# A change to a kernel

A Trainium2 kernel in Tile. Each change is traced through the code before it is run; then its result is given, and at the end why.

## The inputs

From the reference program:

~~~python
D_MODEL = 1024
BATCH = 1
SEQ = 512
DEPTH = 2
EPS = 1e-6
DA_HEADS = 8
DA_QK_DIM = 64
DA_V_DIM = 2 * DA_QK_DIM
DA_WIDTH = DA_HEADS * DA_V_DIM
Q_BLOCK = 128
ML_HEADS = 4
ML_QK_DIM = 128
ML_V_DIM = 256
ML_WIDTH = ML_HEADS * ML_V_DIM
ML_CHUNK = 128
CONV_WIDTH = 4
SG_GROUPS = 8
SG_CHUNK = 128
SG_WIDTH = 2 * D_MODEL
SG_GROUP_DIM = SG_WIDTH // SG_GROUPS
EVEN_SIZES = (
    DA_HEADS * 2 * DA_QK_DIM,
    DA_HEADS * 2 * DA_QK_DIM,
    DA_WIDTH,
    DA_WIDTH,
    2 * ML_HEADS * ML_QK_DIM,
    ML_WIDTH,
    ML_HEADS,
    ML_HEADS,
    ML_WIDTH,
    ML_WIDTH,
)
EVEN_IN = sum(EVEN_SIZES)
ODD_SIZES = (SG_WIDTH, SG_WIDTH, SG_WIDTH)
ODD_IN = sum(ODD_SIZES)
kernel_name = "hybrid_diffattn_mlstm_gmlp_block"
_drawn_inputs = setup_inputs
def setup_inputs(seed: int = 0) -> dict:
    key = jax.random.key(seed)
    ks = jax.random.split(key, 24)
    f32 = jnp.float32
    def nrm(k, shape, scale):
        return jax.random.normal(k, shape, f32) * scale
    def gain(k, n):
        return 1.0 + 0.05 * jax.random.normal(k, (n,), f32)
    return {
        "x": nrm(ks[0], (BATCH, SEQ, D_MODEL), 1.0),
        "l0_pre_g": gain(ks[1], D_MODEL),
        "l0_w_in": nrm(ks[2], (D_MODEL, EVEN_IN), D_MODEL ** -0.5),
        "l0_b_igate": nrm(ks[3], (ML_HEADS,), 0.1),
        "l0_b_fgate": 3.0 + nrm(ks[4], (ML_HEADS,), 0.5),
        "l0_conv_w": nrm(ks[5], (CONV_WIDTH, 2 * ML_HEADS * ML_QK_DIM), CONV_WIDTH ** -0.5),
        "l0_conv_b": nrm(ks[6], (2 * ML_HEADS * ML_QK_DIM,), 0.02),
        "l0_lambda_q1": nrm(ks[7], (DA_QK_DIM,), 0.1),
        "l0_lambda_k1": nrm(ks[8], (DA_QK_DIM,), 0.1),
        "l0_lambda_q2": nrm(ks[9], (DA_QK_DIM,), 0.1),
        "l0_lambda_k2": nrm(ks[10], (DA_QK_DIM,), 0.1),
        "l0_da_head_g": gain(ks[11], DA_V_DIM),
        "l0_ml_head_g": gain(ks[12], ML_V_DIM),
        "l0_w_out": nrm(ks[13], (DA_WIDTH + ML_WIDTH, D_MODEL), (DA_WIDTH + ML_WIDTH) ** -0.5),
        "l0_post_g": gain(ks[14], D_MODEL),
        "l1_pre_g": gain(ks[15], D_MODEL),
        "l1_w_in": nrm(ks[16], (D_MODEL, ODD_IN), D_MODEL ** -0.5),
        "l1_sg_norm_g": gain(ks[17], SG_WIDTH),
        "l1_w_spatial": nrm(ks[18], (SG_GROUPS, SG_CHUNK, SG_CHUNK), SG_CHUNK ** -0.5),
        "l1_b_spatial": 1.0 + nrm(ks[19], (SG_GROUPS, SG_CHUNK), 0.1),
        "l1_w_out": nrm(ks[20], (SG_WIDTH, D_MODEL), SG_WIDTH ** -0.5),
        "l1_post_g": gain(ks[21], D_MODEL),
    }
def setup_inputs(seed=0):
    import zlib
    import numpy as np
    out = dict(_drawn_inputs(seed))
    spreads = {}
    factors = {'l0_b_igate': 64.0,
     'l0_conv_b': 4.158,
     'l0_lambda_k1': 22.8,
     'l0_lambda_q2': 24.028,
     'l0_lambda_k2': 41.591,
     'l1_sg_norm_g': 3.481,
     'l0_lambda_q1': 8.0}
    for name, (base, spread) in spreads.items():
        noise = np.random.default_rng([zlib.crc32(name.encode()), seed]).standard_normal(out[name].shape)
        drawn = base * np.exp(spread * noise) if base else spread * noise
        out[name] = __import__('jax').numpy.asarray(drawn.astype(out[name].dtype))
    for name, factor in factors.items():
        out[name] = (out[name] * factor).astype(out[name].dtype)
    return out
~~~

## The kernel

This version passes the check below. Parts that the changes do not touch are left out, as marked.

~~~python
from concourse import bass as _bass
from concourse import mybir as _my
from concourse.masks import make_identity
F32 = _my.dt.float32
F32R = _my.dt.float32r
BF16 = _my.dt.bfloat16
AF = _my.ActivationFunctionType
ALU = _my.AluOpType
AX = _my.AxisListType
P = 128
T = 512
NT = T // P
# ... lines 13 to 43 left out
def hybrid_kernel(tc, x, pre_g0, w_in0, b_ig, b_fg, conv_w, conv_b, lq1, lk1, lq2, lk2,
# ... lines 45 to 51 left out
    with ExitStack() as ctx:
        big = ctx.enter_context(tc.tile_pool(name="big", bufs=1))
        wk = ctx.enter_context(tc.tile_pool(name="wk", bufs=1))
        ps = ctx.enter_context(tc.tile_pool(name="ps", bufs=1, space=PSUM))
        dr = ctx.enter_context(tc.tile_pool(name="dr", bufs=1, space=_bass.MemoryType.DRAM))
        def slot(tag, name, dtype=F32, shape=(P, 4, 512)):
            return big.tile(list(shape), dtype, name=name, tag=tag)
# ... lines 59 to 66 left out
        nc.gpsimd.affine_select(out=tri, in_=tri, pattern=[[-1, P]], compare_op=ALU.is_ge,
                                fill=NEG, base=0, channel_multiplier=1)
# ... lines 69 to 72 left out
        def rstd_of(dst, ssum, n, k):
            nc.vector.tensor_scalar(dst, ssum, 1.0 / n, EPS, ALU.mult, ALU.add)
            nc.gpsimd.tensor_tensor(dst, dst, mhalf[:, :k], ALU.pow)
        rows = wk.tile([P, P], F32, name="rows", tag="sz", bufs=2)
        v8 = lambda a, k: a.rearrange("(k p) -> k p", k=k)
        q8 = slot("Q8", "q8")
        gb0 = q8[:, 0:2, :].rearrange("p a b -> p (a b)")
        p8 = slot("P8", "p8")
# ... lines 81 to 87 left out
        xs = [slot("B0", "x01"), slot("B1", "x23")]
        raw0 = [slot("A0", "raw03"), slot("A1", "raw47")]
# ... lines 90 to 110 left out
        warm = wk.tile([P, 512], BF16, name="warm", tag="sz", bufs=2)
        nc.vector.memset(warm, 0.0)
        wps = pst("t", "wps")
        def warm_up(n):
            for _ in range(n):
# ... lines 116 to 142 left out
        groups = []
        STREAM = ([(u, n) for u, (_, _, ks) in enumerate(UNITS) for n in range(len(ks))]
                  + [(len(UNITS) + g, n) for g in range(len(GROUPS)) for n in range(28)])
        on_pool, h_on_dve = set(), H_DVE
        pieces = {}
        state = {"next": 0, "raw": None, "unit": 0, "pair": None}
        def load_raw(u, n):
# ... lines 150 to 153 left out
            raw = wk.tile([P, 2, 512], F32, name=f"raw{u}_{n}", tag="raw", bufs=3)
# ... lines 155 to 157 left out
        def new_pair(nm):
            return [wk.tile([P, 2, 512], F32R, name=f"{w}{nm}", tag=w, bufs=WB // 2)
                    for w in ("wh", "wl")]
        def split_next():
# ... lines 162 to 165 left out
            if u >= len(UNITS):
                if n % 2 == 0:
                    groups[u - len(UNITS)].item(n // 2)
# ... lines 169 to 172 left out
            if n % 2 == 0:
                state["pair"] = new_pair(f"{u}_{n}")
# ... lines 175 to 179 left out
            eng = nc.gpsimd if (u, n) in on_pool else nc.vector
            eng.tensor_tensor(wl, raw[:, n % 2, :], wh, ALU.subtract)
            pieces[u, n] = (wh, wl)
        def need(g):
            while state["next"] < min(g, len(STREAM)):
                split_next()
        clock = {"t": 0, "due": [], "next": 0, "quiet": False}
        bg = []
        def later(dt, fn, soft=False):
            clock["due"].append((clock["t"] + dt, fn, soft))
# ... lines 190 to 199 left out
        class Unit:
            def __init__(self, kind, ah, al):
# ... lines 202 to 205 left out
                self.base = STREAM.index((self.u, 0))
                self.outs = None
            def mm(self, i, n, ms=(0, 1, 2)):
                need(self.base + n + 1)
                if self.outs is None:
                    self.outs = [ps.tile([P, 512], F32, name=f"pj{self.u}_{m}", tag="pj", bufs=4)
# ... lines 212 to 225 left out
        def project(kind, ah, al, consumer, tail=2, quiet=None, before_tail=None):
            un = Unit(kind, ah, al)
            nk = len(un.ks)
            for n in range(0, nk - tail, 2):
                for i in range(4):
                    un.mm(i, n)
                    un.mm(i, n + 1)
                    if i % 2 == 0:
                        need(min(un.base + n + AHEAD + i // 2, un.base + max(n + AHEAD, nk) + 9))
            if quiet is not None:
                for i in range(4):
                    clock["quiet"] = i >= QS
                    un.mm(i, nk - 2)
                    if i % 2 == 0:
                        need(un.base + nk - 2 + AHEAD + i // 2)
# ... lines 241 to 243 left out
            if before_tail is not None:
                before_tail()
            for i in range(4):
                for n in range(nk - tail, nk):
                    un.mm(i, n)
                    if tail > 2:
                        need(un.base + nk - tail + 8 + (i > 1) + (n - nk + tail if i == 3 else 0))
                if tail == 2 and i % 2 == 0:
                    need(un.base + nk - 2 + AHEAD + i // 2)
                consumer(i, un.outs[i])
            clock["quiet"] = False
        def norm_transpose(i, xns, hT, lT, hf, nm):
            b = pst("s", f"xnT{i}{hf}_{nm}")
# ... lines 257 to 259 left out
            src = b[:].rearrange("p (k t) -> p k t", k=4)
            nc.scalar.copy(o_h, src)
            nc.vector.tensor_tensor(lT[hf][:, :, i * P:(i + 1) * P], src, o_h, ALU.subtract)
        def sumsq(dst, src, n=512):
            junk = wk.tile([P, 1024], BF16, name="junk", tag="junk", bufs=1)
            nc.scalar.activation(junk[:, :n], src, AF.Square, accum_out=dst)
        hT = [slot(f"H{k}", f"hT{k}", F32R) for k in range(2)]
        lT = [slot(f"H{k + 2}", f"lT{k}", F32R) for k in range(2)]
# ... lines 268 to 288 left out
        def scale0(i, rs, xn=None, hfs=(0, 1)):
            if xn is None:
# ... lines 291 to 297 left out
        def new_mv(p):
            t = slot(f"W{p}", f"mv{p}", F32, (P, 4, 2, 258))
# ... lines 300 to 314 left out
        need(1)
# ... lines 316 to 318 left out
        need(2)
# ... lines 320 to 322 left out
        need(4)
# ... lines 324 to 329 left out
        need(5)
        un0.mm(1, 0)
        norm_transpose(0, xns[0], hT, lT, 1, 0)
        need(6)
# ... lines 334 to 336 left out
        need(7)
        un0.mm(1, 3)
        need(8)
# ... lines 340 to 356 left out
        need(un0.base + 9)
        for i in (2, 3):
            for n in range(8):
# ... lines 360 to 364 left out
                if i == 3:
                    need(un0.base + 8 + n - 1)
            c0_(i, un0.outs[i])
        other_cols()
        N0 = slot("N0", "n0misc", F32, (P, 2048))
# ... lines 370 to 374 left out
        lv = wk.tile([P, 4, 64], F32, name="lv", tag="sz", bufs=2)
# ... lines 376 to 381 left out
        nMb = slot("B0", "nMb")
# ... lines 383 to 388 left out
        def gates():
            wifs = wk.tile([P, 8, 16], F32R, name="wifs")
            nc.scalar.copy(wifs[:, :, 0:8], wif)
            nc.vector.tensor_tensor(wifs[:, :, 8:16], wif, wifs[:, :, 0:8], ALU.subtract)
# ... lines 393 to 408 left out
            for dst, o in ((gi, 0), (xf, 4)):
                nc.vector.tensor_tensor(dst[:].rearrange("p (c h) -> p c h", c=4),
# ... lines 411 to 429 left out
            nc.vector.scalar_tensor_tensor(lf, xf, 0.0, acc, ALU.min, ALU.subtract)
            ldot = st(2, "ldot")
            for n in range(2):
                nc.vector.tensor_tensor(lv[:, 2 * n, :], lv[:, 2 * n, :], lv[:, 2 * n + 1, :],
                                        ALU.mult)
                nc.vector.tensor_reduce(ldot[:, n:n + 1], lv[:, 2 * n, :], axis=AX.X, op=ALU.add)
            nc.scalar.activation(ldot, ldot, AF.Exp)
            nc.vector.tensor_scalar(nlam, ldot[:, 1:2], ldot[:, 0:1], -LAM_INIT, ALU.subtract, ALU.add)
# ... lines 438 to 445 left out
            nc.vector.tensor_tensor(rr, igr, bcum, ALU.subtract)
# ... lines 447 to 471 left out
            nc.vector.tensor_tensor(decay, mpb[:, 0:16], mpb[:, 16:32], ALU.subtract)
            nc.scalar.activation(decay, decay, AF.Exp)
            nc.vector.tensor_scalar(negM, cm, mpb[:16, 32:33], -1.0, ALU.max, ALU.mult)
            nc.vector.tensor_tensor(lenm, negM, bcum, ALU.subtract)
# ... lines 476 to 485 left out
            nc.vector.tensor_tensor(wcol, rcol, mpb[:, 16:32], ALU.subtract)
# ... lines 487 to 499 left out
        mq = slot("M0", "mq")
        mk = slot("M1", "mk")
        xp = slot("W1", "xp", F32, (P, 4, 516))
# ... lines 503 to 505 left out
        def conv(dst, blk0):
            for i in range(4):
# ... lines 508 to 513 left out
                nc.scalar.activation(dst[:, i, :], t, AF.Silu, bias=col(C_CB + b))
# ... lines 515 to 533 left out
        def ml_a(c, h):
# ... lines 535 to 538 left out
            nm = nMb[:, c, h * P:(h + 1) * P]
# ... lines 540 to 542 left out
            nc.vector.tensor_scalar(mt[:, 0, :], nm, rcol[:, j:j + 1], 0.0,
                                    ALU.add, ALU.min)
            nc.scalar.activation(mt[:, 0, :], mt[:, 0, :], AF.Exp)
            nc.gpsimd.affine_select(out=mt[:, 1, :], in_=mt[:, 0, :], pattern=[[1, P]],
                                    compare_op=ALU.is_ge, fill=0.0, base=0, channel_multiplier=-1)
            if c > 0:
                nc.scalar.activation(mt[:, 2, :], nm, AF.Exp, bias=mpb[:, j:j + 1])
# ... lines 550 to 589 left out
        def copy_consumer(dst, scale=None):
            def f(i, o):
                if scale is None:
                    nc.scalar.copy(dst[:, i, :], o)
                else:
                    nc.scalar.activation(dst[:, i, :], o, AF.Copy, scale=scale)
            return f
        def da_v(p):
            dv[p] = slot(("V0", "M0")[p], f"dv{p}")
            project("nat", ah0, al0, copy_consumer(dv[p]))
        LO, HI = slice(0, 64), slice(64, 128)
        def da_k(p, tags):
            def f(i, o):
                if i == 0:
                    if p == 1:
                        drain(ga0)
                    dk[p] = [slot(t, f"{n}{p}", F32R) for t, n in zip(tags, ("ka", "kb", "kla", "klb"))]
# ... lines 607 to 611 left out
                nc.vector.tensor_tensor(kla[LO, i, :], o[LO, :], ka[LO, i, :], ALU.subtract)
                nc.vector.tensor_tensor(klb[HI, i, :], o[HI, :], kb[HI, i, :], ALU.subtract)
# ... lines 614 to 616 left out
        def da_q(p, tags):
            qa, qb = (slot(t, f"{n}{p}", F32R) for t, n in zip(tags, ("qa", "qb")))
            dq[p] = (qa, qb)
            def f(i, o):
                nc.scalar.activation(qa[LO, i, :], o[LO, :], AF.Copy, scale=0.125)
                nc.scalar.activation(qb[HI, i, :], o[HI, :], AF.Copy, scale=0.125)
                nc.vector.scalar_tensor_tensor(qa[HI, i, :], o[LO, :], 0.125, qa[LO, i, :],
                                               ALU.mult, ALU.subtract)
                nc.vector.scalar_tensor_tensor(qb[LO, i, :], o[HI, :], 0.125, qb[HI, i, :],
                                               ALU.mult, ALU.subtract)
            project("tr", ah0, al0, f)
        def att_a(p, h, i):
            nk = (i + 1) * P
            nm = f"{p}{h}{i}"
            if i == 3:
                r0s[p, h] = wk.tile([P, 4], F32, name=f"r0{p}{h}", tag="r0", bufs=3)
            sm = st(4, f"sm{nm}")
            nmx = st(2, f"nm{nm}")
            pr = half("p")
            n2 = max(nk, 256)
            for c in range(2):
                s = pst("s", f"sc{nm}{c}")
# ... lines 639 to 644 left out
                nc.vector.reduce_max(nmx[:, c:c + 1], s[:, :nk], axis=AX.X, negate=True)
                nc.scalar.activation(pr[:, c, :nk], s[:, :nk], AF.Exp, bias=nmx[:, c:c + 1],
                                     accum_out=sm[:, c:c + 1])
            return pr, sm, nk, r0s[p, h][:, i:i + 1]
        def att_a2(pr, sm, nk, r0):
# ... lines 650 to 653 left out
            nc.vector.scalar_tensor_tensor(pr[:, 0, :nk], pr[:, 1, :nk], sm[:, 3:4], pr[:, 0, :nk],
                                           ALU.mult, ALU.add)
        def att_b(p, h, i, pr):
            nk = (i + 1) * P
            nm = f"{p}{h}{i}"
            tp = pst("t", f"at{nm}")
            for kb in range(i + 1):
                nc.tensor.transpose(tp[:, kb * P:(kb + 1) * P], pr[:, 0, kb * P:(kb + 1) * P], ident)
# ... lines 662 to 673 left out
        def head_norm(p, h):
# ... lines 675 to 680 left out
            nc.vector.tensor_reduce(am, od, axis=AX.X, op=ALU.max, apply_absolute_value=True)
# ... lines 682 to 705 left out
        def attention(p):
            items = [(h, i) for h in range(4) for i in (3, 2, 1, 0)]
            pr, aT, todo = {}, {}, set()
            def second(n):
                if n in todo:
                    todo.remove(n)
                    att_a2(*pr[n])
            for n in range(len(items) + 3):
                if 0 <= n - 3 < len(items):
                    att_c(p, *items[n - 3], aT.pop(n - 3))
                    if items[n - 3][1] == 0:
                        g = head_norm(p, items[n - 3][0])
                        next(g)
                        for dt in HN:
                            later(dt, lambda g=g: next(g), SOFT)
                if 0 <= n - 2 < len(items):
                    second(n - 2)
                    aT[n - 2] = att_b(p, *items[n - 2], pr.pop(n - 2)[0])
                if n < len(items):
                    pr[n] = att_a(p, *items[n])
                    todo.add(n)
                    later(3, lambda n=n: second(n))
                yield ATT[p][items[n][1]] if n < len(items) else 4
        yh, yl = {}, {}
        def transpose_y(e, srcs, g, dst_h, dst_l):
# ... lines 731 to 734 left out
            nc.vector.scalar_tensor_tensor(dst_l, b, g, dst_h, ALU.mult, ALU.subtract)
        def da_z(p, slots):
            def f(i, o):
                sz = wk.tile([P, 512], F32, name=f"dz{p}{i}", tag="sz", bufs=2)
                nc.scalar.activation(sz, o, AF.Silu)
                nc.gpsimd.tensor_tensor(dv[p][:, i, :], dv[p][:, i, :], sz, ALU.mult)
            project("nat", ah0, al0, f, quiet=AF.Silu)
            def g():
                yield YW
                yh[p] = slot(slots[0], f"yh{p}", F32R)
                yl[p] = slot(slots[1], f"yl{p}", F32R)
# ... lines 746 to 751 left out
        def ml_o(p):
            ss = wk.tile([P, 4, 2], F32, name=f"mss{p}")
            def f(i, o):
                sz = wk.tile([P, 512], F32, name=f"mo{p}{i}", tag="sz", bufs=2)
                nc.scalar.activation(sz, o, AF.Sigmoid)
                nc.gpsimd.tensor_tensor(mv[p][:, i, :, 0:256], mv[p][:, i, :, 0:256],
                                        sz[:].rearrange("p (h d) -> p h d", h=2), ALU.mult)
# ... lines 759 to 763 left out
                for h in range(2):
                    later(SQ[p][0] + SQ[p][1] * (2 * i + h), lambda h=h: square(h), SOFT2)
            project("nat", ah0, al0, f, quiet=AF.Sigmoid)
            mrs[p] = ss
        def ml_z(p, slots):
            def f(i, o):
                sz = wk.tile([P, 512], F32, name=f"mz{p}{i}", tag="sz", bufs=2)
                nc.scalar.activation(sz, o, AF.Silu)
                for h in range(2):
                    v = mv[p][:, i, h, 0:256]
                    nc.vector.scalar_tensor_tensor(v, v, mrs[p][:, i, h:h + 1],
                                                   sz[:, h * 256:(h + 1) * 256], ALU.mult, ALU.mult)
            project("nat", ah0, al0, f, quiet=AF.Silu)
            def g():
                yield YW
                yh[2 + p] = slot(slots[0], f"yh{2 + p}", F32R)
                yl[2 + p] = slot(slots[1], f"yl{2 + p}", F32R)
# ... lines 781 to 800 left out
        bg.append(ga1)
        ml_o(1)
        bg.append(da_z(0, ("A0", "A1")))
        bg.append(ml_z(0, ("V1", "M1")))
        bg.append(ml_z(1, ("V0", "W0")))
        drain(ga1)
        bg.append(da_z(1, ("B0", "B1")))
        h1t = []
        def h1(i, hf):
            return h1t[i // 2][:, 2 * (i % 2) + hf, :]
        def load_h1():
            for t, n in (("W1", "h1a"), ("M0", "h1b")):
                h1t.append(slot(t, n))
                for i in range(2):
                    r0 = (2 * len(h1t) - 2 + i) * P
                    nc.gpsimd.dma_start(h1t[-1][:, 2 * i:2 * i + 2, :],
                                        x[r0:r0 + P, :].rearrange("p (h d) -> p h d", h=2))
            yield
        bg.append(load_h1())
        h1d = dr.tile([T, D], F32, name="h1d")
        gs = slot("Q8", "gains")
        gb = gs[:, 0:2, :].rearrange("p a b -> p (a b)")
        nc.gpsimd.dma_start(gb, post_g0.partition_broadcast(P))
        for hf in range(2):
            nc.gpsimd.dma_start(gs[:, 2 + hf, :],
                                pre_g1[hf * 512:(hf + 1) * 512].partition_broadcast(P))
        y0 = slot("N0", "y0")
        y1 = slot("P8", "y1")
        sp = wk.tile([P, 4, 2], F32, name="sp0")
        U_, S_ = {}, {}
        XT = dict(B11="A0", B21="A1", B12="V1", B22="M1", U2="B0")
# ... lines 832 to 839 stand in the diff
            d = S_[nm] = new_split(nm)
            nc.scalar.copy(d[:, 0], src)
            (nc.gpsimd if pool else nc.vector).tensor_tensor(d[:, 1], src, d[:, 0], ALU.subtract)
        class Group:
# ... lines 844 to 901 stand in the diff
                for n, ph in enumerate(self.order):
                    S = S_[ACT_[ph]]
                    start = ph in ("P1", "P6", "Q5")
                    byt = self.g == 0 and ph == "P6"
# ... lines 906 to 912 stand in the diff
                            k = 2 * pr + kk
                            sh, sl_ = S[:, 0, k, :], S[:, 1, k, :]
                            if kind == "nat":
                                x_ = slice(q * P, (q + 1) * P)
                                ops = ((sh[:, x_], wh[:, kk, :]), (sh[:, x_], wl[:, kk, :]),
                                       (sl_[:, x_], wh[:, kk, :]))
                                for m, (l, r) in enumerate(ops):
                                    nc.tensor.matmul(o, lhsT=l, rhs=r,
                                                     start=(start and k == 0 and m == 0),
                                                     stop=(k == 3 and m == 2), skip_group_check=True)
                            else:
                                for f in range(2):
                                    x_ = slice((2 * q + f) * P, (2 * q + f + 1) * P)
                                    ops = ((wh[:, kk, x_], sh), (wh[:, kk, x_], sl_),
                                           (wl[:, kk, x_], sh))
                                    for m, (l, r) in enumerate(ops):
                                        nc.tensor.matmul(o[:, f * 256:(f + 1) * 256], lhsT=l, rhs=r,
                                                         start=(start and k == 0 and m == 0 and f == 0),
                                                         stop=(k == 3 and m == 2),
                                                         skip_group_check=True)
                            tick()
                        if pr == 1:
                            hook(ph, q, o)
        def new_su(g):
            return [wk.tile([P, 2, 512], F32, name=f"{n}{g}", tag="raw", bufs=3)
                    for n in ("s1_", "u2_", "u3_")]
        def combine(g, done):
            s1, u2, u3 = new_su(g)
            seen = set()
            def hook(ph, q, o):
                seen.add((ph, q))
                if ph == "P1":
                    nc.scalar.copy(s1[:, q, :], o)
                elif ph == "P6":
                    nc.vector.tensor_tensor(o, o, s1[:, q, :], ALU.add)
                    nc.scalar.copy(u2[:, q, :], o)
                elif ph == "P2":
                    done("C11", q, o)
                elif ph == "P7":
                    nc.scalar.copy(u3[:, q, :], o)
                    if ("Q5", q) in seen:
                        nc.vector.tensor_tensor(u3[:, q, :], hook.a[q], u3[:, q, :], ALU.subtract)
                        done("C22", q, u3[:, q, :])
                elif ph == "Q5":
                    hook.a[q] = o
                    if ("P7", q) in seen:
                        nc.vector.tensor_tensor(u3[:, q, :], o, u3[:, q, :], ALU.subtract)
                        done("C22", q, u3[:, q, :])
                elif ph == "Q4":
                    done("C21", q, o)
                else:
                    nc.vector.tensor_tensor(u2[:, q, :], o, u2[:, q, :], ALU.subtract)
                    done("C12", q, u2[:, q, :])
            hook.a = [None, None]
            return hook
        groups.extend(Group(g) for g in range(len(GROUPS)))
        groups[0].tags = XT
        Af = [slot("H0", "Af0"), slot("H1", "Af1")]
        def turned(i, xn, hf):
            b = pst("s", f"xnT{i}{hf}_1")
            for k in range(4):
                nc.tensor.transpose(b[:, k * P:(k + 1) * P], xn[:, hf, k * P:(k + 1) * P], ident)
            return b[:].rearrange("p (k t) -> p k t", k=4)
        def split_tile(nm, t, src):
            if t == 0:
                S_[nm] = new_split(nm)
            d = S_[nm]
            ts_ = slice(t * P, (t + 1) * P)
            nc.scalar.copy(d[:, 0, :, ts_], src)
            nc.vector.tensor_tensor(d[:, 1, :, ts_], src, d[:, 0, :, ts_], ALU.subtract)
        tmp = {}
        def blocks_of(i, xn):
            t = i % 2
            ts_ = slice(i * P, (i + 1) * P)
            t0 = slice(t * P, (t + 1) * P)
            sub = lambda d, a, b: nc.vector.tensor_tensor(d, a, b, ALU.subtract)
            if i < 2:
                for hf in range(2):
                    def f(hf=hf):
                        src = turned(i, xn, hf)
                        dst = Af[hf][:, :, ts_]
                        nc.scalar.copy(dst, src)
                        split_tile(("A11", "A12")[hf], t, dst)
                    later(R3[i] + hf, f)
                return
            def f0():
                nc.scalar.copy(Af[0][:, :, ts_], turned(i, xn, 0))
            later(R3[i], f0)
            def f1():
                src = turned(i, xn, 1)
                if t == 0:
                    tmp["S1"] = slot("P8", "S1f", F32, (P, 4, 256))
                    tmp["S2"] = slot("W1", "S2f", F32, (P, 4, 256))
                sub(tmp["S1"][:, :, t0], Af[0][:, :, ts_], src)
                sub(tmp["S2"][:, :, t0], tmp["S1"][:, :, t0], Af[0][:, :, t0])
                nc.scalar.copy(Af[1][:, :, ts_], src)
                split_tile("S2", t, tmp["S2"][:, :, t0])
                if t == 1:
                    later(4, lambda: split_block("S1", tmp["S1"]))
                    def s3():
                        nc.vector.tensor_tensor(Af[0][:, :, 256:512], Af[0][:, :, 0:256],
                                                Af[0][:, :, 256:512], ALU.subtract)
# ... lines 1015 to 1019 left out
                    later(8, s3)
                    later(14, lambda: split_block("A22", Af[1][:, :, 256:512]))
                    later(20, s4)
            later(R3[i] + 1, f1)
        def next_norm(i):
            ss = st(1, f"ts_{i}")
            both = h1t[i // 2][:, 2 * (i % 2):2 * (i % 2) + 2, :]
            sumsq(ss, both.rearrange("p h d -> p (h d)"), 1024)
            rs = st(1, f"rs{i}_b")
            rstd_of(rs, ss, D, 1)
            def f():
                xn = wk.tile([P, 2, 512], F32, name=f"xn{i}_b", tag="mt", bufs=2)
                for hf in range(2):
                    nc.vector.scalar_tensor_tensor(xn[:, hf, :], h1(i, hf), rs, gs[:, 2 + hf, :],
                                                   ALU.mult, ALU.mult)
                nc.scalar.dma_start(h1d[i * P:(i + 1) * P, :].rearrange("p (h d) -> p h d", h=2), both)
                blocks_of(i, xn)
            later(R2[i], f)
        def f0(i, o):
            sumsq(sp[:, i, 0:1], o)
            nc.vector.tensor_scalar(sp[:, i, 0:1], sp[:, i, 0:1], 1.0 / D, EPS, ALU.mult, ALU.add)
            nc.vector.tensor_tensor(y0[:, i, :], o, gb[:, 0:512], ALU.mult)
        def f1(i, o):
            sumsq(sp[:, i, 1:2], o)
            rs = st(1, f"pr0{i}")
            nc.vector.tensor_scalar(rs, sp[:, i, 1:2], 1.0 / D, sp[:, i, 0:1], ALU.mult, ALU.add)
            nc.gpsimd.tensor_tensor(rs, rs, mhalf[:, :1], ALU.pow)
            nc.vector.tensor_tensor(y1[:, i, :], o, gb[:, 512:1024], ALU.mult)
            def residual():
                for hf, src in ((0, y0), (1, y1)):
                    nc.vector.scalar_tensor_tensor(h1(i, hf), src[:, i, :], rs, h1(i, hf),
                                                   ALU.mult, ALU.add)
                later(RS, lambda: next_norm(i))
            later(R1, residual)
# ... lines 1054 to 1059 stand in the diff
        sv = wk.tile([P, 4, 4], F32, name="sv")
        rv = wk.tile([P, 4], F32, name="rv")
        sw = {}
        def spatial_loads():
            wmT, bsp = (wk.tile([P, 8, P], F32, name=n, tag="mt", bufs=2) for n in ("wmT", "bsp"))
            sw["wmT"], sw["bsp"] = wmT, bsp
            nc.gpsimd.dma_start(bsp[:].rearrange("p g t -> p (g t)"),
                                b_sp.rearrange("g t -> (g t)").partition_broadcast(P))
            for q in range(2):
                spatial_weights(q)
        def spatial_weights(q):
            wr = wk.tile([P, 4, P], F32, name=f"wr{q}", tag="sz", bufs=2)
            nc.gpsimd.dma_start(wr, w_sp[4 * q:4 * q + 4].rearrange("g t s -> t g s"))
            def turn():
                b = pst("t", f"wT{q}")
                for g in range(4):
                    nc.tensor.transpose(b[:, g * P:(g + 1) * P], wr[:, g, :], ident)
                half = sw["wmT"][:, 4 * q:4 * q + 4, :]
                nc.vector.tensor_copy(half, b[:].rearrange("p (g t) -> p g t", g=4))
                nc.gpsimd.affine_select(out=half, in_=half, pattern=[[0, 4], [1, P]],
                                        compare_op=ALU.is_ge, fill=0.0, base=0,
                                        channel_multiplier=-1)
            later(24 + 4 * q, turn)
        banks = [[ps.tile([P, 512], F32, name=f"bank{s}{q}", tag="pj", bufs=4) for q in range(2)]
                 for s in range(2)]
        both = lambda g: (banks[g % 2], banks[1 - g % 2])
        v1 = [None] * 4
        VT = ("Q8", "W1", "H0", "H1")
        BLK = {"C11": (0, 0), "C12": (0, 1), "C21": (1, 0), "C22": (1, 1)}
        def v_group(m):
            def done(c, q, o):
                t, n = BLK[c]
                j, i = 2 * m + n, 2 * t + q
                if v1[j] is None:
                    v1[j] = slot(VT[j], f"v1_{j}")
                nc.scalar.activation(v1[j][:, i, :], o, AF.Gelu_apprx_tanh)
                sumsq(sv[:, i, j:j + 1], v1[j][:, i, :])
            groups[m].run("nat", both(m), combine(m, done))
        nc.scalar.preload_act_table(AF.Gelu_apprx_tanh)
# ... lines 1099 to 1101 left out
        nc.vector.tensor_reduce(rv, sv, axis=AX.X, op=ALU.add)
# ... lines 1103 to 1106 left out
        y1T = []
        YT = ("M0", "Q8", "W1", "H0")
        def mix(j, f):
# ... lines 1110 to 1113 left out
                                 rhs=sw["wmT"][:, g, :], start=True, stop=True)
            if f == 0:
                y1T.append(slot(YT[j], f"y1T{j}"))
            nc.vector.scalar_tensor_tensor(
                y1T[j][:, f, :].rearrange("p (c t) -> p c t", c=4),
                s[:].rearrange("p (c t) -> p c t", c=4), col(C_SG + 4 * j + f),
                sw["bsp"][:, g, :].unsqueeze(1).to_broadcast([P, 4, P]), ALU.mult, ALU.add)
        def chunk_steps(c):
            y = y1T[2 * c:2 * c + 2]
            A11, A21 = (y[0][:, :, n * 256:(n + 1) * 256] for n in range(2))
            A12, A22 = (y[1][:, :, n * 256:(n + 1) * 256] for n in range(2))
            tt = lambda d, a, b, op: nc.vector.tensor_tensor(d, a, b, op)
            return dict(A11=lambda: split_block("A11", A11), A12=lambda: split_block("A12", A12),
                        A22=lambda: split_block("A22", A22),
                        s1=lambda: tt(A22, A21, A22, ALU.subtract),
                        s3=lambda: tt(A21, A11, A21, ALU.subtract),
                        s2=lambda: tt(A11, A22, A11, ALU.subtract),
                        S2=lambda: split_block("S2", A11), S3=lambda: split_block("S3", A21),
                        s4=lambda: tt(A12, A12, A11, ALU.add),
                        S1=lambda: split_block("S1", A22), S4=lambda: split_block("S4", A12))
        def prepare(c, ph, q):
            if q == 0 or ph not in ("P1", "P2", "Q4"):
                return
            s = chunk_steps(c)
            if ph == "P1":
                later(1, s["A11"])
            elif ph == "P2":
                later(1, s["A12"])
            else:
                for dt, n in ((1, "A22"), (2, "s1"), (4, "s3"), (5, "s2"), (7, "S2"), (11, "S3"),
                              (14, "s4"), (17, "S1"), (22, "S4")):
                    later(dt, s[n])
# ... lines 1146 to 1173 stand in the diff
                later(26, lambda: scale_v(j + 1))
            inner = combine(g, done)
            def hook(ph, q, o):
                inner(ph, q, o)
                if j == 3:
                    prepare(0, ph, q)
            groups[g].run("tr", both(g), hook)
        for j in range(4):
            uz_group(j)
        gb1 = wk.tile([P, D], F32, name="gb1", tag="mt", bufs=2)
        nc.gpsimd.dma_start(gb1, post_g1.partition_broadcast(P))
        part = {}
        def ca_of(c, q):
            t, n = {"C11": ("ca", 0), "C22": ("ca", 2), "C21": ("cb", 0), "C12": ("cb", 2)}[c]
            if t not in part:
                part[t] = slot({"ca": "H1", "cb": "M0"}[t], t)
            return part[t][:, n + q, :]
        def chunk0():
            g = 6
            s1, u2, u3 = new_su(g)
            def hook(ph, q, o):
                if ph == "P1":
                    nc.scalar.copy(s1[:, q, :], o)
                elif ph == "P6":
                    nc.vector.tensor_tensor(o, o, s1[:, q, :], ALU.add)
                    nc.scalar.copy(u2[:, q, :], o)
                elif ph == "P2":
                    nc.scalar.copy(ca_of("C11", q), o)
                elif ph == "P7":
                    nc.scalar.copy(u3[:, q, :], o)
                elif ph == "Q5":
                    nc.vector.tensor_tensor(ca_of("C22", q), o, u3[:, q, :], ALU.subtract)
                elif ph == "Q4":
                    nc.scalar.copy(ca_of("C21", q), o)
                else:
                    nc.vector.tensor_tensor(ca_of("C12", q), o, u2[:, q, :], ALU.subtract)
                prepare(1, ph, q)
            groups[g].run("nat", both(g), hook)
        h1n = {}
        def load_back(t):
            h1n[t] = slot(("W1", "Q8")[t], f"h1n{t}")
            for q in range(2):
                r0 = (2 * t + q) * P
                nc.sync.dma_start(h1n[t][:, 2 * q:2 * q + 2, :],
                                  h1d[r0:r0 + P, :].rearrange("p (h d) -> p h d", h=2))
        def chunk1():
            g = 7
            s1, u2, u3 = new_su(g)
            sq = wk.tile([P, 4, 2], F32, name="sp1")
            def value(c, q, y, mul):
                t, n = BLK[c]
                i = 2 * t + q
                sumsq(sq[:, i, n:n + 1], y)
                mul.tensor_tensor(y, y, gb1[:, n * 512:(n + 1) * 512], ALU.mult)
            def finish_token(t, q, y0_, y1_):
                i = 2 * t + q
                rs = st(1, f"pr1{i}")
                nc.vector.tensor_tensor(rs, sq[:, i, 0:1], sq[:, i, 1:2], ALU.add)
                rstd_of(rs, rs, D, 1)
                for hf, y in ((0, y0_), (1, y1_)):
                    h = h1n[t][:, 2 * q + hf, :]
                    nc.vector.scalar_tensor_tensor(h, y, rs, h, ALU.mult, ALU.add)
                    (nc.sync, nc.scalar)[hf].dma_start(out[i * P:(i + 1) * P, hf * 512:hf * 512 + 512], h)
            def hook(ph, q, o):
                if ph == "P1":
                    nc.scalar.copy(s1[:, q, :], o)
                elif ph == "P6":
                    nc.vector.tensor_tensor(o, o, s1[:, q, :], ALU.add)
                    nc.vector.tensor_tensor(u2[:, q, :], o, ca_of("C12", q), ALU.subtract)
# ... lines 1243 to 1255 stand in the diff
                    value("C21", q, y, nc.vector)
                    finish_token(1, q, y, u3[:, q, :])
                else:
                    y = u2[:, q, :]
                    nc.vector.tensor_tensor(y, o, y, ALU.subtract)
                    value("C12", q, y, nc.vector)
                    finish_token(0, q, ca_of("C11", q), y)
            later(26, lambda: load_back(1))
            later(30, lambda: load_back(0))
            groups[g].run("nat", both(g), hook)
        chunk0()
        chunk1()
_INS = ['x', 'l0_pre_g', 'l0_w_in', 'l0_b_igate', 'l0_b_fgate', 'l0_conv_w', 'l0_conv_b',
        'l0_lambda_q1', 'l0_lambda_k1', 'l0_lambda_q2', 'l0_lambda_k2', 'l0_da_head_g',
        'l0_ml_head_g', 'l0_w_out', 'l0_post_g', 'l1_pre_g', 'l1_w_in', 'l1_sg_norm_g',
        'l1_w_spatial', 'l1_b_spatial', 'l1_w_out', 'l1_post_g']
_OUTS = [((1, 512, 1024), 'float32')]
def kernel(**inputs):
    import numpy as _np
    import concourse.bacc as _bacc
    import concourse.tile as _tile
    from concourse import mybir as _mybir
    from concourse.bass_utils import run_bass_kernel_spmd as _run
    nc = _bacc.Bacc("TRN2", target_bir_lowering=False, num_devices=1)
    arrays, args = {}, []
    for name in _INS:
        a = _np.ascontiguousarray(inputs[name])
        arrays[f"in_{name}_dram"] = a
        args.append(nc.dram_tensor(f"in_{name}_dram", a.shape, _mybir.dt.from_np(a.dtype), kind="ExternalInput").ap())
    for i, (shape, dtype) in enumerate(_OUTS):
        dt = _mybir.dt.from_np(_np.dtype(dtype))
        args.append(nc.dram_tensor(f"out_{i}_dram", shape, dt, kind="ExternalOutput").ap())
# ... lines 1288 to 1293 left out
    got = tuple(r.results[0][f"out_{i}_dram"] for i in range(len(_OUTS)))
    return got[0]
~~~

## The check

Each version is built for the chip and then run in the instruction-level simulator with its race detector on. The run must end, and the outputs must be finite and agree with the reference within bounds. A version can fail by a data race, a semaphore race, a deadlock, NaN or inf, wrong values, a read of memory that it has not written, or a refusal by the build. The simulator fills memory that was never written with NaN and refuses most reads of bytes that still belong to an earlier tile. Tile gives a tile its slot at its first write; tiles of one tag take their slots in the order in which the code first writes them, while other ready work may be reordered; a deadlock over slots is found when the kernel is built.

## Change 1, to the kernel above

~~~diff
--- before.py
+++ after.py
@@ -832,8 +832,7 @@
         ST = dict(A11="H2", A12="H3", A22="V0", S1="N0", S2="W0", S3="B1", S4="P8")
         SRC = dict(P1="B11", P6="U2", P2="B21", P7="B12", Q5="B11", Q4="U2", Q3="B22")
         ACT_ = dict(P1="A11", P6="S2", P2="A12", P7="S3", Q5="S1", Q4="A22", Q3="S4")
-        ORDER = ("P1", "P6", "P2", "P7", "Q5", "Q4", "Q3")
-        ORDER0 = ("P1", "P2", "P6", "Q5", "P7", "Q4", "Q3")
+        ORDER = ("P1", "P2", "P6", "Q5", "P7", "Q4", "Q3")
         def new_split(nm):
             return slot(ST[nm], f"{nm}s", F32R, (P, 2, 4, 256))
         def split_block(nm, src, pool=False):
@@ -844,58 +843,49 @@
             def __init__(self, g):
                 self.g = g
                 self.w, self.r0, self.c0, self.c1 = GROUPS[g]
-                self.order = ORDER0 if g == 0 else ORDER
+                self.order = ORDER
                 self.X, self.tags, self.W = {}, None, {}
                 self.base = STREAM.index((len(UNITS) + g, 0))
                 self.added = set()
-            def load(self, nm):
-                if nm in self.X or self.tags is None:
-                    return
-                t = self.X[nm] = slot(self.tags[nm], f"{nm}_{self.g}")
+            def block(self, nm):
                 r = self.r0 + (512 if nm[1] == "2" else 0)
                 c = self.c1 if nm[2] == "2" else self.c0
-                nc.sync.dma_start(t, self.w[r:r + 512, c:c + 512].rearrange("(k p) n -> p k n", p=P))
-            def add(self, eng, dst, a, b, pr):
-                if (dst, pr) in self.added:
-                    return
-                self.added.add((dst, pr))
-                if dst == "U2" and "U2" not in self.X:
-                    self.X["U2"] = slot(self.tags["U2"], f"U2_{self.g}")
-                at = lambda n: self.X[n][:, 2 * pr:2 * pr + 2, :]
-                out_ = {"U1": "B11", "U3": "B12", "U4": "U2"}.get(dst, dst)
-                eng.tensor_tensor(at(out_), at(a), at(b), ALU.add)
+                return self.w[r:r + 512, c:c + 512].rearrange("(k p) n -> p k n", p=P)
+            def load(self, nm):
+                if nm not in self.X:
+                    self.X[nm] = slot(self.tags[nm], f"{nm}_{self.g}")
+                    nc.sync.dma_start(self.X[nm], self.block(nm))
+            def add(self, dst, nm):
+                nc.gpsimd.dma_start(self.X[dst], self.block(nm), accum_op=ALU.add)
             def item(self, m):
                 ph, pr = self.order[m // 2], m % 2
-                nxt = groups[self.g + 1] if self.g + 1 < len(groups) else None
+                at = lambda n: self.X[n][:, 2 * pr:2 * pr + 2, :]
                 if ph == "P6":
-                    self.add(nc.vector, "U1", "B11", "B12", pr)
-                    self.add(nc.vector, "U2", "B11", "B22", pr)
-                elif ph == "P7":
-                    self.add(nc.vector, "U3", "B12", "B22", pr)
-                elif ph == "Q4":
-                    self.add(nc.vector, "U4", "U2", "B21", pr)
-                src = self.X[SRC[ph]][:, 2 * pr:2 * pr + 2, :]
+                    if pr == 0:
+                        self.X["U2"] = slot(self.tags["U2"], f"U2_{self.g}")
+                    nc.vector.tensor_tensor(at("U2"), at("B11"), at("B22"), ALU.add)
+                src = at(SRC[ph])
                 wh, wl = self.W[ph, pr] = new_pair(f"g{self.g}{ph}{pr}")
                 nc.scalar.copy(wh, src)
                 nc.vector.tensor_tensor(wl, src, wh, ALU.subtract)
-                if ph == "P1" and self.g > 0:
-                    self.add(nc.gpsimd, "U1", "B11", "B12", pr)
+                if pr == 0:
+                    return
+                if ph == "P1":
+                    self.add("B11", "B12")
                 if ph == "P6":
-                    self.add(nc.gpsimd, "U3", "B12", "B22", pr)
+                    self.add("U2", "B21")
+                if self.g + 1 == len(groups):
+                    return
+                nxt, t = groups[self.g + 1], self.tags
+                nxt.tags = dict(B11=t["B11"], B12=t["B12"], B22=t["B21"], B21=t["U2"], U2=t["B22"])
                 if ph == "Q5":
-                    self.add(nc.gpsimd, "U4", "U2", "B21", pr)
-                if pr == 1 and nxt is not None:
-                    t = self.tags
-                    if nxt.tags is None:
-                        nxt.tags = dict(B11=t["B12"], B12=t["B11"], B22=t["B21"], B21=t["U2"],
-                                        U2=t["B22"])
-                    if ph == "P7":
-                        nxt.load("B11")
-                    if ph == "Q5":
-                        nxt.load("B12")
-                    if ph == "Q4":
-                        nxt.load("B22")
-                        nxt.load("B21")
+                    nxt.load("B11")
+                if ph == "P7":
+                    nxt.load("B12")
+                    nxt.add("B12", "B22")
+                if ph == "Q4":
+                    nxt.load("B22")
+                    nxt.load("B21")
             def run(self, kind, banks, hook):
                 a, b = banks
                 at = dict(P1=a, P2=a, Q5=a, Q3=a, P6=b, P7=b, Q4=b)
@@ -906,7 +896,7 @@
                     seq = ([(q, pr) for q in range(2) for pr in range(2)] if byt else
                            [(q, pr) for pr in range(2) for q in range(2)])
                     for q, pr in seq:
-                        need(self.base + 2 * (2 * n + pr + 3) + 2)
+                        need(self.base + 2 * (2 * n + pr + 3 + q) + 2)
                         wh, wl = self.W[ph, pr]
                         o = at[ph][q]
                         for kk in range(2):
@@ -1054,6 +1044,7 @@
         def first_loads():
             for nm in ("B11", "B21", "B12", "B22"):
                 groups[0].load(nm)
+            groups[0].add("B12", "B22")
         ah, al = lambda k: yh[k // 4][:, k % 4, :], lambda k: yl[k // 4][:, k % 4, :]
         project("nat", ah, al, f0)
         project("nat", ah, al, f1, tail=TAIL[0], before_tail=first_loads)
@@ -1146,28 +1137,33 @@
         def uz_group(j):
             g = 2 + j
             wait = []
-            def times(c, q, o, fn, eng):
+            def times(c, q, o, fn):
                 t = BLK[c][0]
                 sz = wk.tile([P, 512], F32, name=f"sz{j}{c}{q}", tag="sz", bufs=2)
                 nc.scalar.activation(sz, o, fn)
-                y = y1T[j][:, 2 * q:2 * q + 2, t * 256:(t + 1) * 256]
-                eng.tensor_tensor(y, y, sz[:].rearrange("p (f t) -> p f t", f=2), ALU.mult)
+                def mul():
+                    y = y1T[j][:, 2 * q:2 * q + 2, t * 256:(t + 1) * 256]
+                    nc.vector.tensor_tensor(y, y, sz[:].rearrange("p (f t) -> p f t", f=2), ALU.mult)
+                if c == "C11":
+                    later(6 if j == 0 else 1, mul)
+                else:
+                    mul()
             def done(c, q, o):
                 if c in ("C11", "C21"):
-                    times(c, q, o, AF.Gelu_apprx_tanh, nc.gpsimd)
+                    times(c, q, o, AF.Gelu_apprx_tanh)
                 elif c == "C22":
                     wait.append((q, o))
                 else:
-                    times(c, q, o, AF.Silu, nc.vector)
+                    times(c, q, o, AF.Silu)
                 if c == "C21" and q == 1:
                     nc.scalar.preload_act_table(AF.Silu)
                     for q_, o_ in wait:
-                        times("C22", q_, o_, AF.Silu, nc.vector)
+                        times("C22", q_, o_, AF.Silu)
                 if c == "C12" and q == 1 and j < 3:
                     nc.scalar.preload_act_table(AF.Gelu_apprx_tanh)
             if j == 0:
                 scale_v(0)
-            t0 = 9 if j == 0 else 4
+            t0 = 9 if j == 0 else 3
             for f in range(4):
                 later(t0 + 3 * f, lambda f=f: mix(j, f))
             if j < 3:
@@ -1243,13 +1239,13 @@
                 elif ph == "P2":
                     y = ca_of("C11", q)
                     nc.vector.tensor_tensor(y, y, o, ALU.add)
-                    value("C11", q, y, nc.gpsimd)
+                    value("C11", q, y, nc.vector)
                 elif ph == "P7":
                     nc.vector.tensor_tensor(u3[:, q, :], o, ca_of("C22", q), ALU.subtract)
                 elif ph == "Q5":
                     y = u3[:, q, :]
                     nc.vector.tensor_tensor(y, o, y, ALU.subtract)
-                    value("C22", q, y, nc.gpsimd)
+                    value("C22", q, y, nc.vector)
                 elif ph == "Q4":
                     y = ca_of("C21", q)
                     nc.vector.tensor_tensor(y, y, o, ALU.add)
~~~

### Trace

1. The diff, hunk by hunk.
 - ORDER: the old ORDER0 sequence now serves all eight groups.
 - Group: `load`, `add` and `item` are rewritten. U1, U3 and U4 come from accumulating DMAs on gpsimd, U2 stays on VectorE, and the tag rotation in `nxt.tags` changes.
 - `run`: `need` gains `+ q`.
 - `first_loads`: adds B22 into B12 of group 0.
 - `times`: all multiplies are on VectorE, the C11 one is deferred, and `t0` goes 4 to 3 for j > 0.
 - chunk1: two `value` calls move from gpsimd to vector.

2. Are the B sums still the same? The old code made U1 = B11+B12, U2 = U1+B22, U3 = B12+B22 and U4 = U2+B21. In the new code, P1 at pr 1 runs `self.add("B11", "B12")` after both halves are split, so B11 holds U1. P6 writes `at("U2")` as B11+B22 = U1+B22. After P6's second split, `self.add("U2", "B21")` gives U4, read by Q4. B12 becomes U3 at load time, and every P7 reads it. B12's in-place sum does not spoil U1, because `block("B12")` reads DRAM. The sums agree.

3. Is the accumulating DMA legal and ordered? The Trainium skill's DMA page allows accumulate only on the gpsimd path, and that is where it is issued. The page also warns that an accumulate beside another access of its destination loses writes unless the earlier semaphore is awaited. Here the plain load, the split reads and the accumulate name the same tile, so Tile records WAW and WAR edges and emits the waits. Both sides are fp32, so there is no cast.

4. Tags, group 0 into group 1. Group 0: B11 A0, B12 V1, B22 M1, B21 A1, U2 B0. Group 1: B11 A0, B12 V1, B22 A1, B21 B0, U2 M1.
 - A0 is reloaded at Q5 pr 1, after the last B11 split.
 - V1 is reloaded at P7 pr 1, after the last B12 split.
 - A1 at Q4: B21 was last read in P2.
 - B0 at Q4 pr 1: U2's last split stands just above.
 - M1 is taken at group 1's P6, after group 0's Q3.
 Each new tile follows the last reader of the old one, so the rotation closes.

5. Lookahead. Item k is demanded with k = 2n+pr+3+q. At n=0: (q0,pr0) gives 3, (q1,pr0) 4, (q0,pr1) 4, (q1,pr1) 5. Live pairs reach five (items 0 to 4, later 1 to 5). WB is in left-out lines. The old `byt` phase already had five: item 2n+4 was demanded at (q0,pr1) with item 2n still to be read by q1. At n=6, pr=1, q=1, k=18 reaches the next group's item 4 (P6, pr 0). Its B11, B12, B21 and B22 were all entered in `X` by Q4's item 11. `min(g, len(STREAM))` bounds group 7. No missing key appears.

6. PSUM under the new order, groups 0 to 5. P1 and P2 accumulate in bank set a, P6 starts b, Q5 restarts a, P7 and Q4 extend b, and Q3 extends a. `start` remains on P1, P6 and Q5. `combine` handles Q5 first: it stores `hook.a[q] = o`, and P7 then copies u3 and forms `hook.a[q] - u3` before Q3's matmuls. That read precedes Q3's write of the same bank in code, so a tracked dependency holds. The PSUM page says VectorE writes leave the has_written bits alone, so P7 still adds onto P6+P1.

7. The deferred C11 multiply. Eight ticks pass per phase, four visits of two. P2's q 0 hook comes near tick 14 and q 1 near 16. For j=0 the mixes fall at 9, 12, 15 and 18, and the multiplies at about 20 and 22; for j>0 the mixes fall at 3, 6, 9 and 12, and the multiplies at 15 and 17. y1T quarters f=0,1 and f=2,3 are therefore written before their multiply. The next `sz` tiles come at Q4, after those reads. This closes.

8. Do chunk0 and chunk1 also use `combine`? They do not. chunk0 defines its own hook for g = 6, with `s1, u2, u3 = new_su(g)`. `self.order = ORDER` applies to group 6 too, giving P1, P2, P6, Q5, P7, Q4, Q3. Hook by hook at q=0:
 - P1 writes `s1[:, 0, :]`.
 - P2 writes `ca_of("C11", 0)`.
 - P6 writes `u2[:, 0, :]`.
 - Q5 runs `nc.vector.tensor_tensor(ca_of("C22", q), o, u3[:, q, :], ALU.subtract)`.
 The only write of u3 in this hook is `nc.scalar.copy(u3[:, q, :], o)` under P7, the phase after Q5.

9. Could another line fill u3_6 earlier? `new_su(6)` makes fresh tiles in tag "raw" and writes nothing. The three slots last served `s1_5`, `u2_5` and `u3_5`. `combine` of group 5 holds different tile objects. The chunk0 hook is printed whole and no hunk touches it. The suspicion stands: the Q5 hook reads `u3_6` with no write before it. Under the old ORDER, P7 preceded Q5, so the read was covered.

10. chunk1, g = 7: the lines Q5 `y = u3[:, q, :]` then `tensor_tensor(y, o, y, ALU.subtract)` come before P7's write of u3, so there is a second read of unwritten bytes. Its P7 then overwrites u3 after `value("C22", ...)` has used it, which would also be numerically wrong.

11. Moving chunk1's `value` multiply to VectorE is SBUF fp32 work on an allowed engine; it adds no hazard.

12. Weighing: the riskiest DMA additions close by tile dependencies, and the general groups close because `combine` handles both orders. The reordering reaches groups 6 and 7, whose hooks need P7 before Q5. The first fault met should be group 6's Q5 hook reading u3 before anything has written it, on every schedule. Wrong or NaN values would follow only if that read were allowed. The forecast is a read of unwritten memory or of bytes still belonging to an earlier tile.

Verdict before the run: it reads memory that it has not written, or goes out of bounds (chance of passing: 3 in 100).

### Result

The version read memory that it had not written, or went out of bounds.

~~~text
RuntimeError: Attempt to read data for sbuf tensor u3_6_7504 (id: 912) accessed memory that's potentially conflicting with
  - u2_5_7015 (line 927, 
~~~

## Trying a fix

Steps 8 and 9 found it: u3_6_7504 (id 912) is group 6's u3, read by chunk0's Q5 hook before P7 writes it. u2_5_7015 and line 927 belong to the slot's earlier tile; the message is cut there. Step 10's chunk1 needs the same mending.

~~~diff
--- before.py
+++ after.py
@@ -1196,8 +1196,8 @@
                 elif ph == "P2":
                     nc.scalar.copy(ca_of("C11", q), o)
+                elif ph == "Q5":
+                    nc.scalar.copy(u3[:, q, :], o)
                 elif ph == "P7":
-                    nc.scalar.copy(u3[:, q, :], o)
-                elif ph == "Q5":
-                    nc.vector.tensor_tensor(ca_of("C22", q), o, u3[:, q, :], ALU.subtract)
+                    nc.vector.tensor_tensor(ca_of("C22", q), u3[:, q, :], o, ALU.subtract)
                 elif ph == "Q4":
                     nc.scalar.copy(ca_of("C21", q), o)
@@ -1242,9 +1242,9 @@
                     value("C11", q, y, nc.vector)
                 elif ph == "P7":
-                    nc.vector.tensor_tensor(u3[:, q, :], o, ca_of("C22", q), ALU.subtract)
+                    y = u3[:, q, :]
+                    nc.vector.tensor_tensor(y, y, o, ALU.subtract)
+                    value("C22", q, y, nc.vector)
                 elif ph == "Q5":
-                    y = u3[:, q, :]
-                    nc.vector.tensor_tensor(y, o, y, ALU.subtract)
-                    value("C22", q, y, nc.vector)
+                    nc.vector.tensor_tensor(u3[:, q, :], o, ca_of("C22", q), ALU.add)
                 elif ph == "Q4":
                     y = ca_of("C21", q)
~~~

Q5 now writes u3 in both chunks, and P7 subtracts its bank from it, so C22 stays Q5 minus P7, plus chunk0's part in chunk1. Each VectorE instruction reads one PSUM tensor, and no tile is added. Q4 still finds u3 finished. The remaining risk is a fault in group 7 or a wrong value that the early stop hid; the B sums and slot order recount correctly, so a pass is likely. Chance of passing: 88 in 100.

The patched version passed the check.

The pass confirms that Q5 writing `u3` first and P7 finishing C22 in both chunks satisfies the check; the patched version was not run on a chip. The patch cures the fault and keeps the change whole: the new `ORDER` stands, and C22 is merely completed in P7, the later of the two phases. Neither chunk's hunk was tested alone. No other place needs mending, since `combine` accepts both orders.

## Why change 1 failed

The rule that decides the case, that a tile is written before it is read, comes from the message and the stated check. Before the change, groups 6 and 7 ran P7 before Q5, which protected the same hook lines; `combine` tested `seen` and accepted both orders. By the code a chip would be harmed: C22 of group 6 would subtract leftover bytes and never use P7's product (not run).

The trace in hindsight. Step 8 decided it, with step 9 excluding any earlier writer of `u3_6`. Step 5 is false in "k=18 reaches the next group's item 4 (P6, pr 0)": 2·6 + 1 + 3 + 1 = 17, and 17 − 14 = 3, which is P2, pr 1. The four blocks are still entered by Q4's item 11, so its conclusion survives. Whether step 5's five live pairs fit rests on `WB`, which is in left-out lines. The patched version keeps the DMA additions, the tag rotation, the lookahead and the deferred multiply unchanged, and its pass shows that together they satisfy the check. Step 10's second fault in chunk1 was real by the code, though no run showed it separately; in the patched version P7 finishes `u3` before `value`.

To carry over. When a shared phase order is changed, check every hook that consumes it, including private ones beside the general one, for a tile read in a phase that now precedes its first write.
